# A change to a kernel

A Trainium2 kernel in raw Bass. Each change is traced through the code before it is run; then its result is given, and at the end why.

## The inputs

From the reference program:

~~~python
D_MODEL = 2048
BATCH = 1
SEQ = 256
DEPTH = 1
D_FF = 5632
A_HEADS = 8
A_HEAD_DIM = 128
Q_LORA = 512
KV_LORA = 256
IDX_HEADS = 16
IDX_DIM = 128
TOPK_MAX = 256
Q_BLOCK = 128
B_HEADS = 8
B_HEAD_DIM = 128
CONV_WIDTH = 4
CHUNK = 64
B_WIDTH = B_HEADS * B_HEAD_DIM
D_MIX = A_HEADS * A_HEAD_DIM + B_WIDTH
IN_SPLITS = (Q_LORA, KV_LORA, IDX_DIM, IDX_HEADS, B_WIDTH, B_WIDTH, B_WIDTH, B_WIDTH, B_HEADS, B_HEADS)
D_IN = sum(IN_SPLITS)
DEEPNORM_ALPHA = (2.0 * DEPTH) ** 0.25
DEEPNORM_BETA = (8.0 * DEPTH) ** -0.25
EPS = 1e-6
kernel_name = 'hybrid_dsa_gdn_macaron_block'
~~~

The reference program's inputs, by name, type and shape:

~~~text
x: float32 [1, 256, 2048]
ffn1_w_gate: float32 [1, 2048, 5632]
ffn1_w_up: float32 [1, 2048, 5632]
ffn1_w_down: float32 [1, 5632, 2048]
ln1_g: float32 [1, 2048]
ln1_b: float32 [1, 2048]
w_in: float32 [1, 2048, 5024]
q_norm_g: float32 [1, 512]
kv_norm_g: float32 [1, 256]
w_uq: float32 [1, 512, 8, 128]
w_uk: float32 [1, 8, 128, 256]
w_uv: float32 [1, 8, 256, 128]
w_q_idx: float32 [1, 512, 2048]
k_idx_ln_g: float32 [1, 128]
k_idx_ln_b: float32 [1, 128]
conv_w: float32 [1, 4, 3072]
a_log: float32 [1, 8]
dt_bias: float32 [1, 8]
o_norm_g: float32 [1, 128]
w_out: float32 [1, 2048, 2048]
ln2_g: float32 [1, 2048]
ln2_b: float32 [1, 2048]
ffn2_w_gate: float32 [1, 2048, 5632]
ffn2_w_up: float32 [1, 2048, 5632]
ffn2_w_down: float32 [1, 5632, 2048]
ln3_g: float32 [1, 2048]
ln3_b: float32 [1, 2048]
~~~

## The kernel

This version passes the check below. Parts that the changes do not touch are left out, as marked.

~~~python
from contextlib import ExitStack
import concourse.bass as bass
from concourse import mybir
ALU = mybir.AluOpType
ACT = mybir.ActivationFunctionType
F32 = mybir.dt.float32
F32R = mybir.dt.float32r
I32 = mybir.dt.int32
AX_X = mybir.AxisListType.X
P = 128
BANK = 512
EPS = 1e-6
ALPHA = 2.0 ** 0.25
UNIT_KT = 2
RAW_SLOTS = 8
SPLIT_SLOTS = 3
# ... lines 17 to 21 left out
KB = 1024
# ... lines 23 to 26 left out
def ring_place(u, units, slots):
    if slots != SPLIT_SLOTS:
        return u % slots
    back = {0: 0, 1: 2, 2: 1}[units % slots]
    middle = max(1, units // 2)
    steps_back = min(max(u - middle, 0), back)
    return (u - 2 * steps_back) % slots
class Stream:
# ... lines 35 to 48 left out
    def index(self, p, it, u):
        return it * self.phases[p].units + (self.base[p] + u)
# ... lines 51 to 55 left out
        earlier = sum(ring_place(v, n, RAW_SLOTS) == s for v in range(u))
        return it * (16 * self.uses(self.phases[p], s)) + 16 * (self.loads[p][s] + earlier + 1)
    def freed(self, p, it, u, slots):
# ... lines 59 to 66 left out
        else:
            prev = [v for v in range(n) if ring_place(v, n, slots) == s]
            c = prev[-1] - n + 1 if prev else -n
            if not over:
                if p > 0:
                    m = self.phases[p - 1].units
                    prev = [v for v in range(m) if ring_place(v, m, slots) == s]
                    before = prev[-1] - m + 1 if prev else -m
                    c = max(c, before) if self.phases[p].iters > 1 else before
                elif isinstance(it, int) and it == 0:
                    return None
        return it * n + (self.base[p] + c)
def hybrid_block(nc, x, x_t, ffn1_w_gate, ffn1_w_up, ffn1_w_down, ln1_g, ln1_b, w_in, q_norm_g, kv_norm_g,
# ... lines 80 to 83 left out
    KT = D // P
# ... lines 85 to 94 left out
    TAPS = conv_w.shape[1]
    S = T * P
# ... lines 97 to 106 left out
    KU = KT // UNIT_KT
    DOWN_U = FT // UNIT_KT
# ... lines 109 to 111 left out
    F1GU, F1D, WA, WZ, WB, WC, WQI, WUQ, WO, F2GU, F2D = range(11)
    QI_CHUNKS, UQ_CHUNKS, QU = IH * ID // BANK, AH * AD // BANK, QT // UNIT_KT
    st = Stream([
        Phase("ffn1 gate and up", GATE_CHUNKS, 2 * KU, BANK),
        Phase("ffn1 down", OUT_CHUNKS, DOWN_U, BANK),
        Phase("w_in: latents and index key", 1, A_ITERS * KU, A_W),
# ... lines 118 to 120 left out
        Phase("w_q_idx", 1, QI_CHUNKS * QU, BANK),
        Phase("w_uq", 1, UQ_CHUNKS * QU, BANK),
        Phase("w_out", OUT_CHUNKS, KU, BANK),
        Phase("ffn2 gate and up", GATE_CHUNKS, 2 * KU, BANK),
# ... lines 125 to 131 stand in the diff
        def at(name, offset, shape, dt=F32):
            return nc.alloc_sbuf_tensor_at(name, shape, dt, offset=offset)
        def mz(name, kb, shape, dt=F32):
            return at(name, MZ + int(kb * KB), shape, dt)
        raw = at("raw", base, [P, RAW_SLOTS, UNIT_KT, BANK])
        whi = at("whi", base + 32 * KB, [P, SPLIT_SLOTS, UNIT_KT, BANK], F32R)
        wlo = at("wlo", base + 44 * KB, [P, SPLIT_SLOTS, UNIT_KT, BANK], F32R)
        xT = at("xT", base + 56 * KB, [P, KT, 2, S], F32R)
        resid = at("resid", base + 88 * KB, [P, T, D])
        hT = mz("hT", 0, [P, FT, 2, S], F32R)
        edge = mz("edge", 16, [P, EDGES, 2, UNIT_KT, BANK], F32R)
# ... lines 143 to 146 left out
        qkvT = mz("qkvT", 0, [P, CONV_TILES, S])
        zab = mz("zab", 24, [P, T, Z_COLS])
        lat = mz("lat", 90.5, [P, T, A_COLS])
        xs = mz("xs", 40, [P, 4, S + TAPS - 1])
# ... lines 151 to 157 left out
        th = mz("th", 66.5, [P, 4, S])
# ... lines 159 to 162 left out
        cqT = mz("cqT", 90.5, [P, QT, 2, S], F32R)
        ckv = mz("ckv", 58.5, [P, T, KR])
        ckvT = mz("ckvT", 60.5, [P, RT, S])
        kidxT = mz("kidxT", 62.5, [P, S])
# ... lines 167 to 181 left out
        qidxT = at("qidxT", base + 56 * KB, [P, IH, S])
        qT = at("qT", base + 72 * KB, [P, AH, S])
        wuk = at("wuk", base + 80 * KB, [P, RT, AH, AD])
        sel = mz("sel", 12, [P, T, S])
        ndist_i = mz("ndist_i", 12, [P, T, S], I32)
# ... lines 187 to 228 left out
        acc0 = psum("acc0", [P, 2, BANK])
        acc1 = psum("acc1", [P, 2, BANK])
# ... lines 231 to 238 left out
        sem = Sems()
        raw_loaded = [sem(f"raw_loaded{i}") for i in range(RAW_SLOTS)]
        hi_done, lo_done, unit_used = sem("hi_done"), sem("lo_done"), sem("unit_used")
        acc0a_done = sem("acc0a_done")
        acc0_free = [sem("acc0a_free"), sem("acc0b_free")]
        acc1_free = [sem("acc1a_free"), sem("acc1b_free")]
# ... lines 245 to 247 left out
        def load_unit(sp, p, it, u, src):
            s = ring_place(u, st.phases[p].units, RAW_SLOTS)
            free = st.freed(p, it, u, RAW_SLOTS)
            if free is not None:
                wait(sp, lo_done, free)
# ... lines 253 to 275 left out
        def split_hi(act, p, it, u):
# ... lines 277 to 279 left out
            act.wait_ge(raw_loaded[r], st.loaded(p, it, u))
            if free is not None:
                wait(act, unit_used, free)
            act.activation(hi[:, s, :, 0:w], raw[:, r, :, 0:w], ACT.Copy).then_inc(hi_done, 1)
        def split_lo(dve, p, it, u):
# ... lines 285 to 287 left out
            dve.wait_ge(hi_done, st.index(p, it, u + 1))
            dve.tensor_tensor(lo[:, s, :, 0:w], raw[:, r, :, 0:w], hi[:, s, :, 0:w].bitcast(F32),
                              ALU.subtract).then_inc(lo_done, 1)
        def token_mm(pe, p, it, u, acc, half, stat, kt0, first, last):
# ... lines 292 to 294 left out
            for k in range(UNIT_KT):
                kt = kt0 + k
# ... lines 297 to 302 left out
        def unit_mm(pe, p, it, u, acc, free, n_chunk, moving, stat, kt0, first, last, a_done=None):
            n = st.phases[p].units
            s = ring_place(u, n, SPLIT_SLOTS)
            pe.wait_ge(lo_done, st.index(p, it, u + 1))
            for half in range(2):
                if first and n_chunk is not None:
                    wait(pe, free[half], n_chunk)
                if moving == "w":
                    ins = token_mm(pe, p, it, u, acc, half, stat, kt0, first, last)
                else:
                    for c in range(2):
                        cols = slice((2 * half + c) * P, (2 * half + c) * P + P)
                        o = acc[:, half, c * S:c * S + S]
                        for k in range(UNIT_KT):
                            hi, lo = stat[:, kt0 + k, 0, :], stat[:, kt0 + k, 1, :]
                            end = last and k == UNIT_KT - 1
                            pe.matmul(o, whi[:, s, k, cols], hi, start=first and k == 0 and c == 0,
                                      stop=False, skip_group_check=True)
                            pe.matmul(o, whi[:, s, k, cols], lo, start=False, stop=False,
                                      skip_group_check=True)
                            ins = pe.matmul(o, wlo[:, s, k, cols], hi, start=False, stop=end,
                                            skip_group_check=True)
                if half == 0 and last and a_done is not None:
                    ins.then_inc(a_done, 1)
            ins.then_inc(unit_used, 1)
        def exit_units(pe, p, stat, by_tile, entry):
            n, it = st.phases[p].units, st.phases[p].iters - 1
            for half in range(2):
                for u in range(n - by_tile, n):
                    if half == 0:
                        pe.wait_ge(lo_done, st.index(p, it, u + 1))
# ... lines 334 to 336 left out
                    if half == 1:
                        ins.then_inc(unit_used, 1)
                if half == 0:
                    ins.then_inc(acc0a_done, 1)
        def halves(bank):
            return bank.rearrange("p (k s) -> p k s", k=2)
# ... lines 343 to 358 left out
        def tile_to_xT_pe(pe, e, q, t):
# ... lines 360 to 363 left out
            pe.wait_ge(sem("ln_out"), 2 * OUT_CHUNKS * (e - 1) + NORM_ORDER.index((q, t)) + 1)
# ... lines 365 to 368 left out
        def tile_to_xT_act(act, e, q, t):
            act.wait_ge(sem("xT_ps"), quarter_of(e, q, t))
            act.activation(xT[:, 4 * q:4 * q + 4, 0, t * P:t * P + P],
                           quarter_bank(q, t).rearrange("p (k s) -> p k s", k=4), ACT.Copy).then_inc(sem("xT_hi"), 1)
# ... lines 373 to 379 left out
        def entry_units(pe, e, p):
            def half_unit(v, half):
                c, k = ENTRY[v]
                pe.wait_ge(lo_done, st.index(p, 0, v + 1))
                pe.wait_ge(sem("xT_lo"), 4 + quarter_of(e, k // 2, half))
                if k == 0:
                    pe.wait_ge((acc0_free, acc1_free)[c][half], (n0, n1)[c][p])
                ins = token_mm(pe, p, 0, v, (acc0, acc1)[c], half, xT, 2 * k, k == 0, k == KU - 1)
                if half == 1:
                    ins.then_inc(unit_used, 1)
                elif c == 0 and k == KU - 1:
                    ins.then_inc(acc0a_done, 1)
# ... lines 392 to 455 left out
        def first_hi(act, kt, landed, done):
            act.wait_ge(landed, 16)
            act.activation(xT[:, kt, 0, :], x_raw[:, kt, :], ACT.Copy).then_inc(done, 1)
        def to_xT_act(act, q):
            if q == 0:
                first_hi(act, slice(0, UNIT_KT), sem("x_first"), sem("xT_hi_first"))
                split_first_hi(act)
                split_hi(act, F1GU, 0, 1)
                first_hi(act, slice(UNIT_KT, 4), sem("x_loaded0"), sem("xT_hi"))
                return
            first_hi(act, slice(4 * q, 4 * q + 4), sem(f"x_loaded{q}"), sem("xT_hi"))
# ... lines 467 to 474 left out
        def to_xT_dve(dve, q):
            if q == 0:
                first_lo(dve, slice(0, UNIT_KT), sem("xT_hi_first"), 1, sem("xT_lo_first"))
                split_first_lo(dve)
                split_lo(dve, F1GU, 0, 1)
                first_lo(dve, slice(UNIT_KT, 4), sem("xT_hi"), 1, sem("xT_lo"))
                return
            first_lo(dve, slice(4 * q, 4 * q + 4), sem("xT_hi"), q + 1, sem("xT_lo"))
# ... lines 483 to 494 left out
        def norm_columns(dve, e, t, cols, done):
            dve.wait_ge(sem("ln_rstd"), T * e + t + 1)
            dve.wait_ge(sem("ln_gains"), 32 * (e + 1))
            dve.scalar_tensor_tensor(out=resid[:, t, cols], in0=resid[:, t, cols], scalar=mv[:, t, 0:1],
                                     in1=ln_g[:, cols], op0=ALU.subtract, op1=ALU.mult).then_inc(sem("ln_mid"), 1)
            dve.wait_ge(sem("ln_mid"), done)
            dve.scalar_tensor_tensor(out=resid[:, t, cols], in0=resid[:, t, cols], scalar=rstd[:, t:t + 1],
                                     in1=ln_b[:, cols], op0=ALU.mult, op1=ALU.add).then_inc(sem("ln_out"), 1)
# ... lines 503 to 539 left out
        def split_first_hi(act):
            for k, (landed, done) in enumerate(((sem("raw_first"), sem("first_split")), (raw_loaded[0], hi_done))):
                act.wait_ge(landed, 16)
                act.activation(whi[:, 0, k, :], raw[:, 0, k, :], ACT.Copy).then_inc(done, 1)
# ... lines 544 to 548 left out
        def first_unit_mm(pe):
            for k in range(UNIT_KT):
                pe.wait_ge((sem("first_split"), lo_done)[k], 2 - k)
# ... lines 552 to 558 left out
            ins.then_inc(unit_used, 1)
# ... lines 560 to 582 left out
        def hT_pe(pe, f, c):
            for half in range(2):
                pe.wait_ge(acc1_free[half], c + n1[GU[f]])
# ... lines 586 to 590 left out
        def hT_act(act, f, c):
            act.wait_ge(sem("hT_ps"), c + f * GATE_CHUNKS)
            act.activation(hT[:, bass.ds(4 * (c - 1), 4), 0, :], tp_pair(0), ACT.Copy).then_inc(sem("hT_hi"), 1)
# ... lines 594 to 598 left out
        def gate_times_up(dve, f, c):
            dve.wait_ge(unit_used, st.index(GU[f], c, 0))
            for t in range(T):
                dve.wait_ge(acc0_free[t], c + n0[GU[f]])
                dve.tensor_tensor(gated[:, t], gated[:, t], acc1[:, t], ALU.mult).then_inc(acc1_free[t], 1)
# ... lines 604 to 638 left out
        def ffn_act(act, f, last):
            def gate_up(c, prev):
# ... lines 641 to 643 left out
                for u in range(LEAD if prev or f == 0 else ENTRY_SPLITS, 2 * KU + LEAD):
# ... lines 645 to 649 left out
                    if u == gate_read:
                        act.wait_ge(unit_used, st.index(GU[f], c, gate_read - 1))
                        if prev or f > 0:
                            act.wait_ge(sem("hT_ps"), c + f * GATE_CHUNKS)
                        act.activation(gated[:], acc0[:], ACT.Tanh, scale=0.5).then_inc(sem("tanh_gate"), 1)
# ... lines 655 to 666 left out
        def resid_add(dve, p, c, scale, in_phase, t):
            cols = bass.ds(c * BANK, BANK)
            if t == 0:
                dve.wait_ge(acc0a_done, c + (n0[p] + 1))
            else:
                dve.wait_ge(unit_used, st.index(p, c, in_phase))
            dve.scalar_tensor_tensor(out=resid[:, t, cols], in0=acc0[:, t], scalar=scale,
                                     in1=resid[:, t, cols], op0=ALU.mult, op1=ALU.add)\
               .then_inc(acc0_free[t], 1)
        def resid_stats(dve, p, c, t):
            dve.wait_ge(acc0_free[t], c + (n0[p] + 1))
# ... lines 678 to 692 left out
        def ffn_dve(dve, f, last):
            def gate_up(c, prev):
# ... lines 695 to 699 left out
                for u in range(LEAD if prev or f == 0 else ENTRY_SPLITS, 2 * KU + LEAD):
# ... lines 701 to 705 left out
                    if u == gate_read:
                        dve.wait_ge(sem("tanh_gate"), c + (f * GATE_CHUNKS + 1))
                        for t in range(T):
                            dve.scalar_tensor_tensor(out=gated[:, t], in0=gated[:, t], scalar=1.0, in1=acc0[:, t],
                                                     op0=ALU.add, op1=ALU.mult).then_inc(acc0_free[t], 1)
# ... lines 711 to 806 left out
        def mixer_pool(pool):
            pool.wait_ge(unit_used, st.index(WA, 0, 0))
# ... lines 809 to 813 left out
            pool.wait_ge(unit_used, st.index(WZ, 0, 0))
            pool.memset(xs[:, :, 0:TAPS - 1], 0.0).then_inc(sem("xs_th_free"), 1)
            pool.wait_ge(sem("lat_ss"), 2 * T)
            pool.wait_ge(sem("k_mv"), T)
            pool.tensor_scalar(rs[:, 0], ss[:, 0], 1.0 / QR, EPS, ALU.mult, ALU.add).then_inc(sem("lat_rs"), 1)
            pool.tensor_scalar(rs[:, 1], ss[:, 1], 1.0 / KR, EPS, ALU.mult, ALU.add).then_inc(sem("lat_rs"), 1)
            pool.tensor_scalar(rs[:, 2], kmv[:, :, 1], EPS, None, ALU.add).then_inc(sem("lat_rs"), 1)
# ... lines 821 to 872 left out
            for lvl in range(1, LEVELS + 1):
# ... lines 874 to 884 left out
                if lvl == 1:
                    pool.wait_ge(unit_used, st.index(WQI, 0, 0))
# ... lines 887 to 891 left out
            pool.iota(ndist_i[:], pattern=[[-P, T], [1, S]], base=0, channel_multiplier=-1).then_inc(sem("ndist"), 1)
# ... lines 893 to 908 left out
            for t in range(T):
                ro = sm("ro")[:, t]
                pool.wait_ge(sem("o_ms"), t + 1)
                pool.tensor_scalar(ro, sm("sso")[:, t], EPS, None, ALU.add).then_inc(sem("o_r"), 1)
# ... lines 913 to 915 left out
            pool.wait_ge(unit_used, st.index(WO, 2, 0))
# ... lines 917 to 920 left out
        def score_bank(i):
            return halves(tp[:, (i + 2) % 4])
        def kT_bank(pair):
            return halves((acc0, acc1)[pair // 2][:, pair % 2])
        def att_first(h):
            return acc0[:, h // 4, (h % 4) * P:(h % 4) * P + P]
        def att_second(h):
            return halves(tp[:, h // 2])[:, h % 2, :]
        def o_bank(h):
            return (acc0[:, 0], acc0[:, 1], tp[:, 2], tp[:, 3])[h % 4][:, 0:S]
        def all_heads(acc):
            return acc[:].rearrange("p b (h c) -> p (b h) c", h=4)
        def yT_banks(q):
            return (acc1[:], tp[:, 0:2])[q].rearrange("p b (k s) -> p (b k) s", k=2)
        def z_of(t):
            return zab[:, t, 0:BW].rearrange("p (h d) -> p h d", d=BD)
        def mixer_act(act):
            def read_tile(p, c, units, dst, t, col0=0):
                if t == 0:
                    act.wait_ge(acc0a_done, c + (n0[p] + 1))
                else:
                    act.wait_ge(unit_used, st.index(p, c, units))
                w = st.phases[p].width
                act.activation(dst[:, t, bass.ds(c * w + col0, w)], acc0[:, t, 0:w], ACT.Copy)\
                   .then_inc(acc0_free[t], 1)
            def read_latents(c, t):
                act.wait_ge(unit_used, st.index(WA, 0, (KU + 4, 2 * KU)[c]))
                act.activation(lat[:, t, c * A_W:c * A_W + A_W], (acc0, acc1)[c][:, t, 0:A_W], ACT.Copy)\
                   .then_inc((acc0_free, acc1_free)[c][t], 1)
# ... lines 950 to 953 left out
            entry_splits_act(act, 1, WA)
            for u in range(ENTRY_SPLITS, 2 * KU + LEAD):
                split_hi(act, WA, 0, u)
                if u in (13, 14):
                    read_latents(0, u - 13)
# ... lines 959 to 965 stand in the diff
                               accum_out=ss[:, 1, t:t + 1]).then_inc(sem("lat_ss"), 1)
            for u in range(LEAD, KU):
                split_hi(act, WZ, 0, u)
                if u in (2, 3):
                    read_latents(1, u - 2)
                if u in (4, 5):
                    latent_squares(u - 4)
# ... lines 973 to 998 stand in the diff
                qkv_chunk(c, True)
            act.wait_ge(sem("lat_norm"), 3 * T)
            def square_group(g):
# ... lines 1002 to 1004 left out
                if g < 4:
                    act.activation(group(ktok, *GROUPS[g]), heads4(token_bank(g)), ACT.Copy).then_inc(sem("ktok"), 1)
            for c in range(C_ITERS):
                for u in range(LEAD, KU + LEAD):
                    i = c * KU + u
                    split_hi(act, WC, c, u)
                    if i == 2:
                        act.wait_ge(sem("lat_ps"), 1)
                        act.activation(cqT[:, :, 0, :], tp_pair(0), ACT.Copy).then_inc(sem("cqT_hi"), 1)
                    if i == 3:
                        act.activation(ckvT[:], halves(tp[:, 2]), ACT.Copy).then_inc(sem("latT"), 1)
                        act.activation(kidxT[:], tp[:, 3, 0:S], ACT.Copy).then_inc(sem("latT"), 1)
# ... lines 1017 to 1032 left out
                    if 13 <= i < 17:
                        n = i - 13
                        act.wait_ge(sem("v_ps"), n + 1)
                        act.activation(group(vb, *GROUPS[n]), heads4(v_bank(n)), ACT.Copy).then_inc(sem("vtok"), 1)
# ... lines 1037 to 1040 left out
                    if 17 <= i < 21:
# ... lines 1042 to 1044 left out
                        act.activation(kbT[:, n % 2], heads4(kbT_bank(n)), ACT.Copy).then_inc(sem("kbT"), 1)
                    if u >= KU:
                        read_tile(WC, c, KU, zab, u - KU)
            def x_first(t):
                act.wait_ge(sem("x0_ps"), t + 1)
                act.activation(xinv[:, t], heads8(x_bank(t)), ACT.Copy).then_inc(sem("x0"), 1)
            x_first(0)
            for w in range(LATENT_UNITS):
# ... lines 1053 to 1055 left out
                if u % QU == QU - 1:
                    j, dst = u // QU, (qidxT if p == WQI else qT)
                    for half in range(2):
                        if half == 0:
                            act.wait_ge(acc0a_done, n0[p] + j + 1)
                        else:
                            act.wait_ge(unit_used, st.index(p, 0, u + 1))
                        act.activation(dst[:, 4 * j + 2 * half:4 * j + 2 * half + 2, :], halves(acc0[:, half]),
                                       ACT.Copy).then_inc(acc0_free[half], 1)
                if w == 0:
                    x_first(1)
                for m in items_behind(w):
                    lvl, kind, t = item(m)
                    if kind == 0:
                        act.wait_ge(sem("t1_ps"), T * (lvl - 1) + t + 1)
                        rows = slice(0, P) if lvl <= LEVELS else LOWER
                        act.activation(t1[rows, t], heads8(x_bank(t)[rows]), ACT.Copy).then_inc(sem("t1"), 1)
                    if kind == 2:
                        act.wait_ge(sem("x_ps"), T * (lvl - 1) + t + 1)
                        rows = slice(0, P) if lvl < LEVELS else UPPER
                        act.activation(xinv[rows, t], heads8(x_bank(t)[rows]), ACT.Copy).then_inc(sem("x_up"), 1)
                if w % 2:
                    split_hi(act, p, 0, u + LEAD)
                if 1 <= w < 5:
                    t, cols = (w - 1) // 2, slice(BANK * ((w - 1) % 2), BANK * ((w - 1) % 2) + BANK)
                    act.wait_ge(acc0_free[t], n0[WQI])
                    wait(act, sem("z"), w - 2)
                    act.activation(thz[:, w % 2], zab[:, t, cols], ACT.Tanh, scale=0.5).then_inc(sem("thz"), 1)
# ... lines 1084 to 1089 left out
            for pair in range(AH // 2):
                act.wait_ge(sem("kT_ps"), pair + 1)
                act.activation(kT[:, 2 * pair:2 * pair + 2, :], kT_bank(pair), ACT.Copy).then_inc(sem("kT"), 1)
# ... lines 1093 to 1104 left out
            def values(t):
                act.wait_ge(sem("vatt_ps"), t + 1)
                act.activation(vatt[:, t], all_heads((acc1, acc0)[t]), ACT.Copy).then_inc(sem("vatt"), 1)
# ... lines 1108 to 1113 left out
            for b in range(2):
                four("state", b + 1, b, state, acc1)
            act.wait_ge(sem("o0_ps"), 1)
            act.activation(o_first[:], all_heads(acc0), ACT.Copy).then_inc(sem("o_out"), 1)
            exps(2)
            for b in range(2):
                four("vnew1", b + 1, b, vnew1, acc1)
# ... lines 1121 to 1123 left out
            act.activation(pT0[:, :, 0:P], tp[:, 0:2].rearrange("p b (h q) -> p (b h) q", h=4), ACT.Copy)\
               .then_inc(sem("pT_part0"), 1)
            act.wait_ge(sem("oq_ps"), 1)
            act.activation(o_state[:], all_heads(acc0), ACT.Copy).then_inc(sem("o_out"), 1)
            def second_keys(i):
                act.wait_ge(sem("pT_ps"), i + 1)
                act.activation(pT1[:, SOFTMAX[i][1]], heads4(pT_bank(i, 1)), ACT.Copy).then_inc(sem(f"pT_part{i}"), 1)
            second_keys(1)
            act.wait_ge(sem("o1_ps"), 1)
            act.activation(o_second[:], all_heads(acc1), ACT.Copy).then_inc(sem("o_out"), 1)
            second_keys(2)
            def oT_hi(h):
                act.wait_ge(sem("oT_ps"), h + 1)
                act.activation(xT[:, h, 0, :], o_bank(h), ACT.Copy).then_inc(sem("oT_hi"), 1)
# ... lines 1138 to 1142 left out
            for q in range(2):
                split_hi(act, WO, 0, 3 + q)
                act.wait_ge(sem("yT_ps"), q + 1)
                act.activation(xT[:, AH + 4 * q:AH + 4 * q + 4, 0, :], yT_banks(q), ACT.Copy)\
# ... lines 1147 to 1152 left out
            for u in range(LEAD, KU + SPLIT_SLOTS):
                split_hi(act, WO, OUT_CHUNKS - 1, u)
        def gate_exps(act):
            act.wait_ge(sem("gate_in"), 2)
# ... lines 1157 to 1163 left out
        def mixer_dve(dve):
            entry_splits_dve(dve, 1, WA)
            for u in range(ENTRY_SPLITS, 2 * KU + LEAD):
                split_lo(dve, WA, 0, u)
            key = slice(QR + KR, QR + KR + ID)
# ... lines 1169 to 1175 stand in the diff
                    dve.wait_ge(sem("k_stats"), t + 1)
                    dve.bn_aggr(kmv[:, t], kstats[:, t]).then_inc(sem("k_mv"), 1)
                dve.tensor_scalar(widx[:], lat[:, :, QR + KR + ID:A_COLS], W_SCALE, None, ALU.mult)\
                   .then_inc(sem("widx"), 1)
            def latent_norms(t):
# ... lines 1181 to 1189 left out
                dve.scalar_tensor_tensor(out=lat[:, t, key], in0=lat[:, t, key], scalar=rs[:, 2, t:t + 1],
                                         in1=ki_b[:], op0=ALU.mult, op1=ALU.add).then_inc(sem("lat_norm"), 1)
            for u in range(LEAD, KU + LEAD):
                split_lo(dve, WZ, 0, u)
                if u == 4:
# ... lines 1195 to 1201 stand in the diff
                        dst = qkvT[:, bass.ds(4 * c + j, 1), :].rearrange("p a s -> p (a s)")
                        w = cw[:, tap, bass.ds(4 * c + j, 1)]
                        if step == 0:
                            dve.tensor_scalar(dst, xs[:, j, tap:tap + S], w, None, ALU.mult)\
                               .then_inc(sem("conv_sum"), 1)
                        else:
# ... lines 1208 to 1213 stand in the diff
                                         in1=qkvT[:, bass.ds(4 * c, 4), :], op0=ALU.add, op1=ALU.mult)\
                   .then_inc(sem("xs_th_free"), 1)
            def gate_inputs():
                for t in range(T):
                    dve.wait_ge(acc0_free[t], n0[WB])
                dve.wait_ge(sem("delta_gains"), 48)
                dve.tensor_tensor(sm("xa"), zab[:, :, BW:BW + BH], dtb[:].unsqueeze(1).to_broadcast([P, T, BH]),
                                  ALU.add).then_inc(sem("gate_in"), 1)
                dve.wait_ge(sem("gate_in"), 1)
                dve.scalar_tensor_tensor(out=sm("ax"), in0=sm("xa"), scalar=-1.0, in1=sm("xa"), op0=ALU.mult,
                                         op1=ALU.max).then_inc(sem("gate_in"), 1)
# ... lines 1225 to 1232 stand in the diff
                dve.tensor_scalar(sm("beta"), sm("tb"), 0.5, 0.5, ALU.mult, ALU.add).then_inc(sem("beta"), 1)
# ... lines 1234 to 1242 stand in the diff
                    if u in (5, 6) and not prev:
# ... lines 1244 to 1249 stand in the diff
                qkv_chunk(c, True)
            def sum_group(g):
                i, t, hh = SQ_ORDER[g]
                dve.wait_ge(sem("qk_sq"), g + 1)
                dve.reduce_sum(sm(("rq", "rk")[i])[:, t, G8 * hh:G8 * hh + G8], heads4(sqs[:, g % 2]), AX_X)\
                   .then_inc(sem("qk_ss"), 1)
            def decay_differences(n):
# ... lines 1257 to 1259 left out
                for k in range(G8):
                    h = G8 * hh + k
                    dve.scalar_tensor_tensor(out=dT[:, t, h], in0=sum_bank(n)[:, k * P:k * P + P],
                                             scalar=sm("lk")[:, t, h:h + 1], in1=not_ahead[:],
                                             op0=ALU.subtract, op1=ALU.add).then_inc(sem("dT_diff"), 1)
# ... lines 1265 to 1275 left out
            def kk_times_decay(n):
# ... lines 1277 to 1279 left out
                for rows, cols in ((UPPER, slice(0, P)), (LOWER, LOWER)):
                    heads = slice(G8 * hh, G8 * hh + G8)
                    dve.tensor_tensor(aT[rows, t, heads, 0:cols.stop - cols.start], heads4(v_bank(n))[rows, :, cols],
                                      dT[rows, t, heads, cols], ALU.mult).then_inc(sem("kk_m"), 1)
# ... lines 1284 to 1286 left out
                dve.wait_ge(sem("dT"), n + 1)
                dve.tensor_tensor(group(aiT, t, hh), heads4(sum_bank(n)), group(dT, t, hh), ALU.mult)\
                   .then_inc(sem("qk_m"), 1)
            def y_first(t):
# ... lines 1291 to 1298 stand in the diff
            for c in range(C_ITERS):
                for u in range(LEAD, KU + LEAD):
                    i = c * KU + u
                    split_lo(dve, WC, c, u)
                    if i == 2:
                        conv(B_ITERS - 1, 1, range(0, 2))
                    if i == 3:
                        conv(B_ITERS - 1, 1, range(2, TAPS))
# ... lines 1307 to 1316 left out
                    if i == 12:
                        dve.wait_ge(sem("qk_ss"), SQ_GROUPS)
                        dve.tensor_scalar(two("rq"), two("rq"), 4 * EPS, None, ALU.add).then_inc(sem("qk_r"), 1)
# ... lines 1320 to 1323 left out
                    if i == 14:
                        factors()
                        dve.wait_ge(sem("gc"), 1)
                        dve.scalar_tensor_tensor(out=sm("lk"), in0=sm("lk"), scalar=0.5, in1=sm("gc"), op0=ALU.mult,
                                                 op1=ALU.add).then_inc(sem("gc"), 1)
# ... lines 1329 to 1338 left out
            for w in range(LATENT_UNITS):
# ... lines 1340 to 1344 left out
                for m in items_behind(w):
                    lvl, kind, t = item(m)
                    if kind == 1:
# ... lines 1348 to 1351 left out
                        elif lvl == LEVELS:
# ... lines 1353 to 1360 left out
                if 2 <= w < 10:
                    i = (w - 2) % 4
                    t, cols = i // 2, slice(BANK * (i % 2), BANK * (i % 2) + BANK)
                    if w < 6:
                        dve.wait_ge(sem("thz"), i + 1)
                        dve.scalar_tensor_tensor(out=zab[:, t, cols], in0=thz[:, (i + 1) % 2], scalar=1.0,
                                                 in1=zab[:, t, cols], op0=ALU.add, op1=ALU.mult)\
                           .then_inc(sem("z"), 1)
                    else:
                        dve.wait_ge(sem("z"), i + 1)
                        zt = zab[:, t, cols].rearrange("p (h d) -> p h d", d=BD)
# ... lines 1372 to 1374 left out
            for pair in range(SCORE_ITEMS // T):
                for hh in range(2):
                    for t in range(T):
# ... lines 1378 to 1382 left out
                        else:
                            dve.wait_ge(sem("score_acc"), T * (h - 1) + t + 1)
                            dve.scalar_tensor_tensor(out=dst, in0=src, scalar=w, in1=dst, op0=ALU.mult, op1=ALU.add)\
# ... lines 1386 to 1409 left out
            def logits(t, heads):
                n = (t + 1) * P
                for h in heads:
                    dve.wait_ge(sem("att_ps"), AH // 2 + h // 4 + 1 if t == 0 else h // 2 + 1)
                    slope = 2.0 ** (-8.0 * (h + 1.0) / AH)
                    dve.scalar_tensor_tensor(out=(prob0, prob1)[t][:, h, :], in0=ndist[:, t, 0:n],
                                             scalar=slope / A_SCALE, in1=(att_first, att_second)[t](h)[:, 0:n],
                                             op0=ALU.mult, op1=ALU.add).then_inc(sem("att_z"), 1)
            def select(i):
                t, heads = SOFTMAX[i]
                n, m = (t + 1) * P, heads.stop - heads.start
                prob = (prob0, prob1)[t][:, heads]
# ... lines 1422 to 1431 stand in the diff
                t, heads = SOFTMAX[i]
                n, m = (t + 1) * P, heads.stop - heads.start
                prob = (prob0, prob1)[t][:, heads]
                dve.wait_ge(sem("prob_exp"), EXPS[i])
# ... lines 1436 to 1446 left out
            for b in range(2):
                dve.wait_ge(sem("nkcd_ps"), b + 1)
                dve.tensor_scalar(nkcdT[:, 4 * b:4 * b + 4, :], heads4(acc0[:, b]), -1.0, None, ALU.mult)\
# ... lines 1450 to 1456 left out
            def o_mean_square(t):
                dve.wait_ge(sem("o_sq"), t + 1)
                dve.reduce_sum(sm("co")[:, t], o_squares[:, t], AX_X).then_inc(sem("o_red"), 1)
# ... lines 1460 to 1471 left out
            def oT_lo(h):
                dve.wait_ge(sem("oT_hi"), h + 1)
                dve.tensor_tensor(xT[:, h, 1, :], o_bank(h), xT[:, h, 0, :].bitcast(F32), ALU.subtract)\
# ... lines 1475 to 1482 left out
            for i in (1, 2):
                dve.wait_ge(sem("pT_ps"), i + 1)
                dve.tensor_copy(pT0[:, SOFTMAX[i][1], P:S], heads4(pT_bank(i, 0))).then_inc(sem(f"pT_part{i}"), 1)
# ... lines 1486 to 1489 left out
            dve.tensor_tensor(o_second[:], o_second[:], o_state[:], ALU.add).then_inc(sem("o_sum"), 1)
# ... lines 1491 to 1498 left out
            for q in range(2):
                split_lo(dve, WO, 0, 3 + q)
                dve.wait_ge(sem("y_hi"), q + 1)
                rows = xT[:, AH + 4 * q:AH + 4 * q + 4, :, :]
# ... lines 1503 to 1509 left out
                    split_lo(dve, WO, c, u)
                into_resid(dve, WO, c, 1.0 / ALPHA, KU)
            for u in range(LEAD, KU + SPLIT_SLOTS):
# ... lines 1513 to 1525 stand in the diff
                    pe.transpose(tp_pair(0)[:, k, t * P:t * P + P], lat[:, t, k * P:k * P + P], ident[:])
                for k in range(RT):
                    pe.transpose(halves(tp[:, 2])[:, k, t * P:t * P + P], ckv[:, t, k * P:k * P + P], ident[:])
                ins = pe.transpose(tp[:, 3, t * P:t * P + P], lat[:, t, QR + KR:QR + KR + ID], ident[:])
            ins.then_inc(sem("lat_ps"), 1)
            def token_major(g):
                i, t, hh = SQ_ORDER[g]
                if g < 2:
                    pe.wait_ge(acc1_free[g], n1[F2GU])
# ... lines 1535 to 1548 left out
            def v_tokens(n):
                t, hh = GROUPS[n]
                if n == 0:
                    pe.wait_ge(sem("cqT_lo"), 1)
                    pe.wait_ge(sem("xs_th_free"), B_ITERS + 1)
# ... lines 1554 to 1590 left out
                for k in range(G8):
                    h = G8 * hh + k
                    ins = pe.matmul(sum_bank(n)[:, k * P:k * P + P], kT_of(h, t), qT_of(h, t), start=True, stop=True)
                ins.then_inc(sem("qk_ps"), 1)
# ... lines 1595 to 1601 stand in the diff
                        ins = pe.matmul(x_bank(t)[rows, cols64(h)], yinv[rows, t, h], ident[rows, rows],
                                        start=True, stop=True)
                ins.then_inc(sem("x0_ps"), 1)
            def t1_mm(lvl, t):
# ... lines 1606 to 1641 left out
            for i in range(C_ITERS * KU):
                c, u = i // KU, i % KU
                unit_mm(pe, WC, c, u, acc0, acc0_free, c + n0[WC], "w", xT, 2 * u, u == 0, u == KU - 1, acc0a_done)
# ... lines 1645 to 1684 left out
            for half in range(2):
                pe.wait_ge(acc0_free[half], n0[WO])
# ... lines 1687 to 1801 left out
        def _(sp):
            def load_x_tiles(kt, landed):
                sp.dma_start(x_raw[:, kt, :], x_t[:, kt, :]).then_inc(landed, 16)
            def load_x(q):
                load_x_tiles(slice(UNIT_KT if q == 0 else 4 * q, 4 * q + 4), sem(f"x_loaded{q}"))
            load_x_tiles(slice(0, UNIT_KT), sem("x_first"))
# ... lines 1808 to 1812 left out
            for n, (t, c0, c1) in enumerate(LAST_PIECES):
                sp.wait_ge(sem("ln_out"), 2 * T * OUT_CHUNKS + n + 1)
                cols = slice(c0, c1)
                sp.dma_start(out_v[:, t, cols], resid[:, t, cols]).then_inc(sem("stored"), 16)
# ... lines 1817 to 1819 left out
        def _(pool):
# ... lines 1821 to 1825 left out
            pool.wait_ge(unit_used, st.index(F1D, OUT_CHUNKS - 1, KT // UNIT_KT))
# ... lines 1827 to 1829 left out
            pool.wait_ge(unit_used, st.index(F2D, OUT_CHUNKS - 1, KT // UNIT_KT))
# ... lines 1831 to 1876 left out
~~~

## The check

Each version is built for the chip and then run in the instruction-level simulator with its race detector on. The run must end, and the outputs must be finite and agree with the reference within bounds. A version can fail by a data race, a semaphore race, a deadlock, NaN or inf, wrong values, a read of memory that it has not written, or a refusal by the build. The simulator fills memory that was never written with NaN and refuses most reads of bytes that still belong to an earlier tile.

## Change 1, to the kernel above

~~~diff
--- before.py
+++ after.py
@@ -125,7 +125,7 @@
         Phase("ffn2 down", OUT_CHUNKS, DOWN_U, BANK),
     ])
     n0 = {F1GU: 0, F1D: 11, WA: 15, WZ: 16, WB: 17, WC: 23, WQI: 26, WUQ: 30, WO: 32, F2GU: 36, F2D: 47}
-    n1 = {F1GU: 0, WA: 11, F2GU: 12}
+    n1 = {F1GU: 0, WA: 11, WB: 12, F2GU: 18}
     with ExitStack() as ctx:
         base = 16512
         MZ = base + 104 * KB
@@ -959,7 +959,7 @@
             squares = squares_room[:]
             def latent_squares(t):
                 act.wait_ge(acc0_free[t], n0[WZ])
-                act.wait_ge(acc1_free[t], n1[F2GU])
+                act.wait_ge(acc1_free[t], n1[WB])
                 act.activation(squares[:, 1024 * t:1024 * t + QR], lat[:, t, 0:QR], ACT.Square,
                                accum_out=ss[:, 0, t:t + 1]).then_inc(sem("lat_ss"), 1)
                 act.activation(squares[:, 1024 * t + QR:1024 * t + QR + KR], lat[:, t, QR:QR + KR], ACT.Square,
@@ -973,26 +973,19 @@
             read_acc0(WZ, 0, KU, zab, C_ITERS * C_W)
             def conv_tanh(c):
                 act.wait_ge(sem("conv_sum"), c * 16 + 16)
+                act.wait_ge(sem("xs_th_free"), c + 1)
                 act.activation(th[:], qkvT[:, bass.ds(4 * c, 4), :], ACT.Tanh, scale=0.5)\
                    .then_inc(sem("qkv_tanh"), 1)
             def qkv_chunk(c, prev):
                 for u in range(LEAD, KU + LEAD):
                     split_hi(act, WB, c, u)
-                    if u == 4 and prev:
+                    if u == 5 and prev:
                         conv_tanh(c - 1)
                     if u == 4 and not prev:
                         gate_exps(act)
                     if u == 6 and not prev:
                         act.wait_ge(sem("gate_act"), 1)
                         act.activation(sm("spl"), sm("ax"), ACT.Ln, bias=1.0).then_inc(sem("gate_act"), 1)
-                act.wait_ge(sem("xs_th_free"), c + 1)
-                for half in range(2):
-                    if half == 0:
-                        act.wait_ge(acc0a_done, c + (n0[WB] + 1))
-                    else:
-                        act.wait_ge(unit_used, st.index(WB, c, KU))
-                    act.activation(xs[:, 2 * half:2 * half + 2, TAPS - 1:], halves(acc0[:, half]), ACT.Copy)\
-                       .then_inc(acc0_free[half], 1)
             qkv_chunk(0, False)
             act.wait_ge(sem("lat_ss"), 2 * T)
             with act.Fori(1, B_ITERS) as c:
@@ -1169,7 +1162,7 @@
             def key_stats():
                 for t in range(T):
                     dve.wait_ge(acc0_free[t], n0[WZ])
-                    dve.wait_ge(acc1_free[t], n1[F2GU])
+                    dve.wait_ge(acc1_free[t], n1[WB])
                 for t in range(T):
                     dve.bn_stats(kstats[:, t], lat[:, t, key]).then_inc(sem("k_stats"), 1)
                 for t in range(T):
@@ -1195,7 +1188,8 @@
                     key_stats()
             dve.wait_ge(sem("cw"), 16)
             def conv(c, half, steps):
-                dve.wait_ge(acc0_free[half], c + (n0[WB] + 1))
+                for bank in range(2):
+                    dve.wait_ge((acc0_free, acc1_free)[half][bank], c + ((n0, n1)[half][WB] + 1))
                 for step in steps:
                     tap = TAPS - 1 - step
                     for j in (2 * half, 2 * half + 1):
@@ -1208,6 +1202,20 @@
                             dve.wait_ge(sem("conv_sum"), c * 16 + 8 * half + 2 * (step - 1) + j % 2 + 1)
                             dve.scalar_tensor_tensor(out=dst, in0=xs[:, j, tap:tap + S], scalar=w, in1=dst,
                                                      op0=ALU.mult, op1=ALU.add).then_inc(sem("conv_sum"), 1)
+            def products_sum(c, j, prev):
+                if j == 0 and prev:
+                    dve.wait_ge(sem("conv_sum"), c * 16)
+                elif j == 0:
+                    dve.wait_ge(sem("xs_th_free"), 1)
+                if j % 2 == 0:
+                    dve.wait_ge(sem("qkv_part"), c * 2 + (j // 2 + 1))
+                elif j == 1:
+                    dve.wait_ge(acc0a_done, c + (n0[WB] + 1))
+                else:
+                    dve.wait_ge(unit_used, st.index(WB, c, KU))
+                parts = (acc0, acc1)[j // 2][:, j % 2].rearrange("p (n s) -> p s n", n=2)
+                dve.reduce_sum(xs[:, j, TAPS - 1:], parts, AX_X)\
+                   .then_inc((acc0_free, acc1_free)[j // 2][j % 2], 1)
             def conv_silu(c):
                 dve.wait_ge(sem("qkv_tanh"), c + 1)
                 dve.scalar_tensor_tensor(out=qkvT[:, bass.ds(4 * c, 4), :], in0=th[:], scalar=1.0,
@@ -1225,8 +1233,8 @@
             def gates():
                 dve.wait_ge(sem("gate_act"), 4)
                 dve.scalar_tensor_tensor(out=sm("sp"), in0=sm("xa"), scalar=0.0, in1=sm("spl"), op0=ALU.max,
-                                         op1=ALU.add).then_inc(sem("gate_mid"), 1)
-                dve.wait_ge(sem("gate_mid"), 1)
+                                         op1=ALU.add).then_inc(sem("gate_in"), 1)
+                dve.wait_ge(sem("gate_in"), 3)
                 dve.scalar_tensor_tensor(out=sm("g"), in0=sm("sp"), scalar=-1.0,
                                          in1=alog[:].unsqueeze(1).to_broadcast([P, T, BH]), op0=ALU.mult,
                                          op1=ALU.mult).then_inc(sem("g"), 1)
@@ -1234,9 +1242,9 @@
             def qkv_chunk(c, prev):
                 for u in range(LEAD, KU + LEAD):
                     split_lo(dve, WB, c, u)
-                    if u == 2 and prev:
+                    if u == 3 and prev:
                         conv(c - 1, 1, range(TAPS))
-                    if u == 5 and prev:
+                    if u == 6 and prev:
                         conv_silu(c - 1)
                     if u == 3 and not prev:
                         gate_inputs()
@@ -1244,6 +1252,8 @@
                         latent_norms(u - 5)
                     if u == 8 and not prev:
                         gates()
+                for j in range(4):
+                    products_sum(c, j, prev)
                 conv(c, 0, range(TAPS))
             qkv_chunk(0, False)
             with dve.Fori(1, B_ITERS) as c:
@@ -1291,8 +1301,8 @@
                 dve.wait_ge(sem("kk_m"), 4 * (t + 1))
                 dve.tensor_tensor(yinv[:, t], aT[:, t, :, 0:HALF],
                                   pair_quarter[:, 0].unsqueeze(1).to_broadcast([P, BH, HALF]), ALU.mult)\
-                   .then_inc(sem("pairs"), 1)
-                dve.wait_ge(sem("pairs"), t + 1)
+                   .then_inc(sem("y0"), 1)
+                dve.wait_ge(sem("y0"), 2 * t + 1)
                 dve.tensor_tensor(yinv[:, t], ident_quarter[:].unsqueeze(1).to_broadcast([P, BH, HALF]),
                                   yinv[:, t], ALU.subtract).then_inc(sem("y0"), 1)
             dve.wait_ge(sem("masks"), MASKS)
@@ -1422,10 +1432,10 @@
                 dve.wait_ge(sem("sel"), T)
                 dve.wait_ge(sem("att_z"), AH * t + heads.stop)
                 dve.tensor_tensor(prob, prob, sel[:, t, 0:n].unsqueeze(1).to_broadcast([P, m, n]), ALU.add)\
-                   .then_inc(sem("att_sel"), 1)
-                dve.wait_ge(sem("att_sel"), i + 1)
+                   .then_inc(sem("att_max"), 1)
+                dve.wait_ge(sem("att_max"), 2 * i + 1)
                 dve.reduce_max(amax[:, t, heads], prob, AX_X).then_inc(sem("att_max"), 1)
-                dve.wait_ge(sem("att_max"), i + 1)
+                dve.wait_ge(sem("att_max"), 2 * i + 2)
                 dve.tensor_scalar(nmax[:, t, heads], amax[:, t, heads], -A_SCALE, None, ALU.mult)\
                    .then_inc(sem("att_nmax"), 1)
             def normalise(i):
@@ -1513,13 +1523,29 @@
                 split_lo(dve, WO, OUT_CHUNKS - 1, u)
             exit_tiles(dve, 1, WO, 1.0 / ALPHA)
         def mixer_pe(pe):
+            def qkv_unit(c, u):
+                s = ring_place(u, KU, SPLIT_SLOTS)
+                pe.wait_ge(lo_done, st.index(WB, c, u + 1))
+                for j in range(4):
+                    bank = (acc0, acc1)[j // 2][:, j % 2]
+                    if u == 0:
+                        pe.wait_ge((acc0_free, acc1_free)[j // 2][j % 2], c + (n0, n1)[j // 2][WB])
+                    cols = slice(j * P, j * P + P)
+                    for k in range(UNIT_KT):
+                        kt = UNIT_KT * u + k
+                        pe.matmul(bank, whi[:, s, k, cols], xT[:, kt, :, :], start=u == 0 and k == 0, stop=False,
+                                  skip_group_check=True)
+                        ins = pe.matmul(bank[:, 0:S], wlo[:, s, k, cols], xT[:, kt, 0, :], start=False,
+                                        stop=u == KU - 1 and k == UNIT_KT - 1, skip_group_check=True)
+                    if u == KU - 1 and j < 3:
+                        ins.then_inc(acc0a_done if j == 1 else sem("qkv_part"), 1)
+                ins.then_inc(unit_used, 1)
             entry_units(pe, 1, WA)
             for u in range(KU):
                 unit_mm(pe, WZ, 0, u, acc0, acc0_free, n0[WZ], "w", xT, 2 * u, u == 0, u == KU - 1, acc0a_done)
             with pe.Fori(0, B_ITERS) as c:
                 for u in range(KU):
-                    unit_mm(pe, WB, c, u, acc0, acc0_free, c + n0[WB], "x", xT, 2 * u, u == 0, u == KU - 1,
-                            acc0a_done)
+                    qkv_unit(c, u)
             pe.wait_ge(sem("lat_norm"), 3 * T)
             for t in range(T):
                 for k in range(QT):
@@ -1595,7 +1621,7 @@
             def cols64(h):
                 return slice(h * HALF, h * HALF + HALF)
             def x_first(t):
-                pe.wait_ge(sem("y0"), t + 1)
+                pe.wait_ge(sem("y0"), 2 * t + 2)
                 pe.wait_ge(sem("kbT"), 4)
                 for h in range(BH):
                     for rows in QUARTERS:
~~~

### Trace

1. The hunks in order.
 - `n1` gains `WB: 12`, and `F2GU` goes from 12 to 18: targets of `acc1_free`.
 - `latent_squares` waits on `n1[WB]` instead of `n1[F2GU]`.
 - Scalar `conv_tanh` gains `xs_th_free >= c + 1` and moves from u=4 to u=5. The Scalar copy of `acc0` to `xs` goes, with its waits on `xs_th_free`, `acc0a_done` and `unit_used`.
 - `key_stats` waits on `n1[WB]`.
 - `conv` waits on two banks' frees, of `acc0` or `acc1`.
 - New Vector `products_sum` reads four PSUM banks and writes `xs`.
 - `gates`: `gate_mid` becomes `gate_in` at 3.
 - Vector chunk: conv at u=3, silu at u=6, four sums at the end.
 - `pairs` merges into `y0`; `att_sel` merges into `att_max`.
 - PE: `qkv_unit` replaces `unit_mm` for WB and uses `qkv_part`. `x_first` waits `y0 >= 2t+2`.

2. Counts of `acc1_free`. `read_latents(1, t)` brings each half to 12 in WZ at u=2 and 3. WB has 23-17 = 6 iterations, and `products_sum` with j=2, 3 adds one to each half per iteration, so the end is 18. That equals the new `n1[F2GU]`, which `entry_units`, `hT_pe` and `token_major` use. Could a wait placed during WZ now ask for 18 too early? The two printed ones, `latent_squares` and `key_stats`, became `n1[WB]` = 12, the old number. `token_major(g<2)` comes after the WB loop, where 18 orders it behind the sums that read `acc1`. Unprinted lines may use the name, and are not guessed at.

3. Arithmetic of `qkv_unit`. D=2048 gives KT=16 and KU=8; S=256. The moving operand `xT[:, kt, :, :]` is 2×256 = 512 columns, within the 512-column limit, and `bank` is 512 fp32, one 2 KiB bank. `whi·[hi, lo]` fills columns 0:256 and 256:512, and `wlo·hi` adds to 0:256. `parts` has shape [P, 256, 2]; summing the last axis gives whi·hi + wlo·hi + whi·lo, the same three products as before. Column block j went to `xs[:, 2*half + c]` before, and j = 2*half + c, so the placement agrees.

4. Does any start flag destroy a sum? Start is set only at u=0, k=0, once per bank, on the matmul that writes all 512 columns. The Trainium skill (PSUM page) says such a matmul clears the written bits of the bank and overwrites, and later ones add where the bits are set. The next matmul, on `bank[:, 0:S]`, therefore adds. Each j has its own bank, so no other start clears it. Only 0:S ever gets a stop flag; that page says the last flag has no observable effect, and `skip_group_check=True` stands on both calls. Finite and right.

5. Bank handover. For c=0, PE waits for `acc0_free` at 17 and `acc1_free` at 12, both reached by Scalar reads. For c=3 the targets are 20 and 15, after sums 0 to 2. For c=5 they are 22 and 17. At u=7, j=0 raises `qkv_part` to 2c+1, j=1 raises `acc0a_done` to c+18, j=2 raises `qkv_part` to 2c+2, and j=3 raises `unit_used`. The sums wait for exactly `c*2 + 1`, `c + 18`, `c*2 + 2` and `st.index(WB, c, KU)`. Each increment rides on the last matmul of its bank, and the skill's TensorE page says matmuls complete in order. While Vector reads bank j, PE writes only other banks, and a return to j is held by its free. No collision.

6. Mixed incrementers. `acc0_free` is raised by Scalar to 17, by Vector to 23, then by Scalar in WC. Can two race? PE starts WB after 17, and Vector's first sum waits for PE; PE starts WC after 23, and Scalar's read waits for PE at `acc0a_done`. Each handover is a chain. `acc1_free` passes 12 the same way.

7. Ownership of `xs`. For c=0, the sum waits `xs_th_free >= 1`, the Pool memset of columns 0:3, so the later `conv(0, 0)` reads written edges. For c≥1 it waits `conv_sum >= c*16`: four taps times four j per chunk, so c=1 wants 16, c=5 wants 80, every conv of c-1 complete, including the half run at u=3. Read after write: `conv(c, 0)` waits both `acc0_free` banks at c+18, and `conv(c, 1)` both `acc1_free` banks at c+13; for c=5 that is 23 and 18, met by the sums' own completion increments. The Vector page's warning on same-engine reads is covered.

8. Ownership of `th`. The removed Scalar wait also kept tanh c from overwriting `th` before silu c-1. The new line asks for c+1 = one memset plus silus 0..c-1. At c=0 it asks for the memset, which the old chunk-0 wait gave. `xs_th_free` is first raised by Pool and then by Vector, whose silu 0 follows Vector's own wait for 1, so the value 1 has one source. PE's later wait for `B_ITERS + 1` = 7 still counts right.

9. Does the new schedule lock? In chunk c, Vector at u=3 needs `hi_done` for u=3, which Scalar gives before its tanh at u=5. Scalar's tanh(c-1) needs `conv_sum` at 16c, from Vector at u=3, and `xs_th_free >= c`, from silu c-2 in the previous chunk. Vector's silu(c-1) at u=6 follows `split_lo` 6, which needs Scalar's hi 6, issued after the tanh. PE unit 3 needs only lo 3, and frees the slot for unit 6. At the chunk's end, the lead units of the next chunk are split before the sums. Because WZ reads latents at u=2 of a loop from LEAD, LEAD is at most 2, so with three slots those splits want at most unit 6 of the current chunk used. PE reaches unit 7 without any sum of chunk c. No cycle.

10. Weight slots: does `unit_used` still cover every read? It is attached to the j=3, k=1 `wlo` matmul, the last of the unit. Completion in order covers the earlier ones.

11. Operand legality. `reduce_sum` has one PSUM input with inner step 256 elements and fp32 output in SBUF; Vector may read PSUM. The 512-column matmul pairs a two-dimensional output with a [2, 256] moving free shape of equal size; xT's hi and lo are adjacent in [P, KT, 2, S]. Whether the builder compares shapes by dimension is not printed, and the Trainium skill does not say.

12. Merged semaphores. `gate_in`: xa 1, ax 2, sp 3. Scalar's `gate_exps` waits 2, and the third increment follows `gate_act >= 4`, so its wait cannot be overtaken. `y0`: t=0 gives 1 and 2, t=1 gives 3 and 4; the inner waits are 1 and 3, PE's are 2 and 4. `att_max`: item i gives 2i+1 and 2i+2; for i=2 they are 5 and 6, matching both waits. All increments are Vector's, in sequence. Other uses of the dropped names could stand only in unprinted lines.

13. Weighing. No printed line yields a certain fault. The remaining doubts are hidden users of `n1[F2GU]` or of the removed names, and the matmul shape pairing. The riskiest new access is the Vector write of `xs` over taps that the previous chunk still reads; `dve.wait_ge(sem("conv_sum"), c * 16)` closes it. For `th`, `act.wait_ge(sem("xs_th_free"), c + 1)` does. The forecast is a pass.

Verdict before the run: it passes the check (chance of passing: 88 in 100).

### Result

The version passed the check.

## Why change 1 passed

A near version failed with a data race:

~~~text
PsumBankConflict: PSUM bank conflict (core 0): PE WRITE(acc1) and the earlier DVE READ(acc1) both use PSUM bank 2, partitions 0-31, and nothing orders them: the earlier instruction is DVE instruction #569 and engine PE is only synchronized with DVE instructions through #568.
Prior Instruction I-3633 : DVE TensorReduce wait:S[s_qkv_part]>=R[DVE_tmp_3630] out=[dt.float32@xs_62_set+521:[[1036, 128], [1, 256]]] in=[dt.float32@acc1_set:[[1024, 128], [1, 256], [256, 2]]] op=AluOpType.add axis=AxisListType.X  update:S[s_acc1a_free]++1
[cut]
~~~

From that version to this one:

~~~diff
--- before.py
+++ after.py
@@ -126,5 +126,5 @@
     ])
     n0 = {F1GU: 0, F1D: 11, WA: 15, WZ: 16, WB: 17, WC: 23, WQI: 26, WUQ: 30, WO: 32, F2GU: 36, F2D: 47}
-    n1 = {F1GU: 0, WA: 11, WB: 12, F2GU: 15}
+    n1 = {F1GU: 0, WA: 11, WB: 12, F2GU: 18}
     with ExitStack() as ctx:
         base = 16512
~~~

WB now shares `acc1` with the mixer's later users, so the easiest place to break was the handover after the WB loop. Each half of `acc1_free` stands at 12 after `read_latents(1, t)`. The six WB iterations then add one each, from the `products_sum` calls with j=2 and j=3, giving 18. The line that keeps the handover right is `n1 = {F1GU: 0, WA: 11, WB: 12, F2GU: 18}`. `token_major(g)` waits with `pe.wait_ge(acc1_free[g], n1[F2GU])`, which now asks for the last sum.

The near version differs only in `F2GU: 15`. That value is reached after three sums, so the wait no longer covers the later ones. Its message names a PE write of `acc1` against the DVE TensorReduce #569. That instruction waits on `qkv_part`, writes `xs` from element 521 (2·259+3, so j=2) and raises `acc1a_free`. PE was synchronized only through #568. The PE writer is not named; it is likely `token_major(0)`, with #569 the sum of the last iteration.

The deciding rule comes from the PSUM page and the message: two engines on one bank and quadrant must be ordered. The counts come from the code. Within the loop the banks are held by `c + (n0, n1)[j // 2][WB]`, which both versions have.

The trace in hindsight. The forecast was right. Step 2 decided it: 12 plus six sums is 18, and `token_major` is named as the access that the number orders.

Step 9 is false in "frees the slot for unit 6". With eight units `ring_place` gives slots 0, 1, 2, 0, 1, 0, 1, 2, so unit 3 frees slot 0 for unit 5; unit 6 takes slot 1 from unit 4. The finding of no cycle still holds, since unit 4 is split before the tanh at u=5.

The other numbers recount correctly. Steps 2, 11 and 12 left doubts on unprinted lines or the builder: other users of `n1[F2GU]`, the matmul shape pairing, the dropped semaphore names. The pass settles these for the check, not for a chip.

To carry over. When a phase starts using a PSUM buffer whose release is tracked by cumulative semaphore targets, add one per release per loop iteration and recompute the target of every later user, including the first PE write after the loop.
